# A change to a kernel

A Trainium2 kernel in raw Bass. Each change is traced through the code before it is run; then its result is given, and at the end why.

## The inputs

From the reference program:

~~~python
D_MODEL = 1024
BATCH = 1
SEQ = 256
DEPTH = 2
RMS_EPS = 1e-6
CONV_WIDTH = 4
N_BRANCH = 3
LRU_WIDTH = 1024
LRU_BLOCKS = 16
LRU_BLOCK_DIM = LRU_WIDTH // LRU_BLOCKS
LRU_C = 8.0
GDN_HEADS = 8
GDN_DK = 128
GDN_DV = 128
GDN_QK_WIDTH = GDN_HEADS * GDN_DK
GDN_V_WIDTH = GDN_HEADS * GDN_DV
GDN_CHUNK = 64
RWKV_HEADS = 16
RWKV_HD = 64
RWKV_WIDTH = RWKV_HEADS * RWKV_HD
RWKV_DECAY_RANK = 64
RWKV_ICLR_RANK = 64
RWKV_GATE_RANK = 128
RWKV_GN_EPS = 64e-5
RWKV_SIZES = (RWKV_WIDTH, RWKV_WIDTH, RWKV_WIDTH, RWKV_DECAY_RANK, RWKV_ICLR_RANK, RWKV_GATE_RANK)
RWKV_IN_WIDTH = sum(RWKV_SIZES)
RWKV_OFFSETS = tuple(sum(RWKV_SIZES[:i + 1]) for i in range(len(RWKV_SIZES) - 1))
IN_SIZES = (LRU_WIDTH, LRU_WIDTH, 2 * GDN_QK_WIDTH + GDN_V_WIDTH, GDN_V_WIDTH, GDN_HEADS, GDN_HEADS, RWKV_IN_WIDTH, N_BRANCH * D_MODEL)
IN_WIDTH = sum(IN_SIZES)
IN_OFFSETS = tuple(sum(IN_SIZES[:i + 1]) for i in range(len(IN_SIZES) - 1))
PEER_HEADS = 8
PEER_NKEYS = 128
~~~

The reference program's inputs, by name, type and shape:

~~~text
x: float32 [1, 256, 1024]
norm_mix_w: float32 [2, 1024]
norm_ffn_w: float32 [2, 1024]
final_norm_w: float32 [1024]
w_in: float32 [2, 1024, 12560]
lru_conv_w: float32 [2, 4, 1024]
lru_conv_b: float32 [2, 1024]
lru_w_a: float32 [2, 16, 64, 64]
lru_b_a: float32 [2, 1024]
lru_w_x: float32 [2, 16, 64, 64]
lru_b_x: float32 [2, 1024]
lru_lambda: float32 [2, 1024]
gdn_conv_w: float32 [2, 4, 3072]
gdn_a_log: float32 [2, 8]
gdn_dt_bias: float32 [2, 8]
gdn_norm_w: float32 [2, 128]
rwkv_mu: float32 [2, 3328]
rwkv_w0: float32 [2, 1024]
rwkv_w_up: float32 [2, 64, 1024]
rwkv_a0: float32 [2, 1024]
rwkv_a_up: float32 [2, 64, 1024]
rwkv_g_up: float32 [2, 128, 1024]
rwkv_k_k: float32 [2, 1024]
rwkv_k_a: float32 [2, 1024]
rwkv_r_k: float32 [2, 16, 64]
rwkv_lnx_w: float32 [2, 1024]
rwkv_lnx_b: float32 [2, 1024]
merge_b: float32 [2, 3072]
p_lru: float32 [2, 1024, 1024]
p_gdn: float32 [2, 1024, 1024]
p_rwkv: float32 [2, 1024, 1024]
w_out: float32 [2, 1024, 1024]
peer_wq: float32 [2, 1024, 2048]
peer_keys: float32 [2, 8, 2, 128, 128]
peer_u: float32 [2, 16384, 1024]
peer_v: float32 [2, 16384, 1024]
~~~

## The kernel

This version passes the check below. Parts that the changes do not touch are left out, as marked.

~~~python
import math
from contextlib import ExitStack
import concourse.bass as bass
from concourse import mybir
F32 = mybir.dt.float32
U32 = mybir.dt.uint32
F32R = mybir.dt.float32r
ALU = mybir.AluOpType
ACT = mybir.ActivationFunctionType
AX = mybir.AxisListType
P = 128
T = 256
D = 1024
KT = D // P
NB = T // P
# ... lines 16 to 20 left out
CH = 64
# ... lines 22 to 35 left out
        self.sem, self.book, self.name, self.looped, self.n = sem, book, name, looped, 0
# ... lines 37 to 42 left out
    def one(self, label=None):
        self.n += 1
        if label:
            self.book[self.name, label] = self.n
        return 1
# ... lines 48 to 52 left out
    def at(self, label, i=0):
        return (i + 1) * self.per() + self.index(label) if self.looped else self.index(label)
# ... lines 55 to 63 left out
def _program(nc, ctx, A, out, book):
# ... lines 65 to 81 left out
        at = sum(n for other, n in CONST_COLS[:[x for x, _ in CONST_COLS].index(name)])
# ... lines 83 to 88 left out
    after = const("after")
# ... lines 90 to 98 left out
        return nc.alloc_sbuf_tensor_at(name, [P, *shape], F32, offset=arena_at + 4 * at)
    x_parts = split_pair("x_parts", MIXER, 2, KT, T)
    w_parts = split_pair("w_parts", MIXER + 2 * KT * T, 2, 2, KT * P)
# ... lines 102 to 108 stand in the diff
    class Region:
        def __init__(self, at):
            self.at_ = at
# ... lines 112 to 123 left out
    xn = base(KT, T)
    PEER = base.at_
    ya, yb, yc = base(KT, T), base(KT, T), base(KT, T)
# ... lines 127 to 135 left out
    def rmsnorm(tag, w, dst, ahead=None):
        V, E, S, G = steps(tag + "_vec"), steps(tag + "_pe"), steps(tag + "_act"), steps(tag + "_pool")
        r = Region(BRANCH)
        sq, hw, rs, root = r(KT, T), r(KT, T), r(T), r(1)
# ... lines 140 to 142 left out
        with nc.Block() as block:
# ... lines 144 to 148 left out
            def _(v):
                for k in range(0, KT // 2, 2):
                    v.tensor_tensor(sq[:, k:k + 2], h[:, k:k + 2], h[:, k:k + 2], ALU.mult).then_inc(V.sem, V.one(f"sq{k}"))
# ... lines 152 to 159 left out
            def _(te):
                turn(te, banks[1], 3)
                for n, k in enumerate((0, 2, 4, 6)):
                    te.wait_ge(*((V.sem, V.at(f"sq{k}")) if k < KT // 2 else (S.sem, S.at(f"sq{k}"))))
# ... lines 164 to 169 left out
            def _(a):
                for k in range(KT // 2, KT, 2):
                    a.activation(sq[:, k:k + 2], h[:, k:k + 2], ACT.Square).then_inc(S.sem, S.one(f"sq{k}"))
                for k in range(KT):
                    a.activation(hw[:, k], h[:, k], ACT.Copy, scale=w[:, k:k + 1]).then_inc(S.sem, S.one("hw"))
# ... lines 175 to 185 left out
    def project(te, ps, slot, x=None, ks=range(KT)):
# ... lines 187 to 190 left out
    class Split:
# ... lines 192 to 194 left out
        def cols(self, half):
            return slice(half * KT * P // 2, (half + 1) * KT * P // 2)
        def round(self, a, raw, n, parity, halves=(0, 1)):
            for half in halves:
                a.wait_ge(self.used, 2 * n + half + 1)
                a.activation(f32r(w_parts[:, 0, parity, self.cols(half)]), raw[:, self.cols(half)], ACT.Copy).then_inc(self.high, 1)
        def rest(self, v, raw, n, parity, halves=(0, 1)):
            for half in halves:
                v.wait_ge(self.high, 2 * n + half + 1)
                v.tensor_tensor(f32r(w_parts[:, 1, parity, self.cols(half)]), raw[:, self.cols(half)],
                                w_parts[:, 0, parity, self.cols(half)], ALU.subtract).then_inc(self.low, 1)
        def free(self, sp, n):
            sp.wait_ge(self.low, 2 * n + 2)
        def project(self, te, ps, n, parity, part, x_parts=x_parts):
# ... lines 209 to 220 left out
        def skip(self, engine, sem, n, tiles, prime=0):
            engine.wait_ge(sem, prime + 2 * n)
            engine.sem_inc(sem, 2 * tiles)
    def softplus_exp(a, S, x, e, tag):
        a.activation(e, x, ACT.Abs).then_inc(S.sem, S.one())
        a.wait_ge(S.sem, S.now())
        a.activation(e, e, ACT.Exp, scale=-1.0).then_inc(S.sem, S.one(tag + "_e"))
# ... lines 228 to 245 left out
    class Lru:
# ... lines 247 to 255 left out
        def tensor(self, te, between):
            S, E = self.S, self.E
            te.wait_ge(self.pload, 32)
            for k in range(KT):
                if k >= 2:
                    te.wait_ge(S.sem, S.at(f"i{k - 2}"))
                te.matmul(banks[4 + k % 2][:, 0:T], self.wax[:, k, 0, :], yb[:, k, :], start=True, stop=True)\
                    .then_inc(E.sem, E.one(f"r{k}"))
                te.matmul(banks[6 + k % 2][:, 0:T], self.wax[:, k, 1, :], yb[:, k, :], start=True, stop=True)\
                    .then_inc(E.sem, E.one(f"i{k}"))
                between(k)
# ... lines 267 to 270 left out
        def scalar(self, a, tile, between):
            V, S, E, par, c, rr, aa, bb = self.V, self.S, self.E, self.par, self.c, self.rr, self.aa, self.bb
            for k in range(KT):
                a.wait_ge(E.sem, E.at(f"r{k}"))
                a.activation(rr[:, k, :], banks[4 + k % 2][:, 0:T], ACT.Sigmoid, bias=par[:, k, c["ba"]:c["ba"] + 1])\
                    .then_inc(S.sem, S.one(f"r{k}"))
                a.wait_ge(E.sem, E.at(f"i{k}"))
# ... lines 278 to 298 stand in the diff
        def vector_first(self, v):
            V, S, lam_n = self.V, self.S, self.small[0]
            v.wait_ge(self.pload, 32)
# ... lines 302 to 306 left out
        def vector(self, v, tile, between):
            V, S, rr, ii, aa, bb = self.V, self.S, self.rr, self.ii, self.aa, self.bb
            spl = self.small[4]
            for k in range(KT):
                v.wait_ge(S.sem, S.at(f"i{k}"))
# ... lines 312 to 334 stand in the diff
                    .then_inc(V.sem, V.one("scan"))
            v.wait_ge(V.sem, V.now())
            v.wait_ge(S.sem, S.at("gelu"))
            v.tensor_tensor(ya, ya, rr, ALU.mult).then_inc(V.sem, V.one("ya"))
# ... lines 339 to 341 left out
    def invert64_pe(te, E, S, V, G, i, NLM, T_, TT, X, bX, bY, bYT, fill, whole=False):
# ... lines 343 to 348 left out
        for lev in range(1, N_LEVELS):
# ... lines 350 to 353 left out
            blocks(bX, NLM[:, lev - 1], T_).then_inc(E.sem, E.one(f"{t}X"))
            fill(lev, 0)
            te.wait_ge(S.sem, S.at(f"{t}X", i))
# ... lines 357 to 359 left out
            if whole or lev < N_LEVELS - 1:
                blocks(bY, TT, X).then_inc(E.sem, E.one(f"{t}Y"))
            blocks(bYT, X, TT).then_inc(E.sem, E.one(f"{t}YT"))
            fill(lev, 1)
    def invert64_act(a, E, S, i, X, bX, fill):
        for lev in range(1, N_LEVELS):
            a.wait_ge(E.sem, E.at(f"inv{lev}X", i))
            a.activation(X, bX[:, 0:4 * CH].rearrange("p (m c) -> p m c", m=4), ACT.Copy).then_inc(S.sem, S.one(f"inv{lev}X"))
            fill(lev)
    def invert64_vec(v, E, V, i, T_, TT, bY, bYT, fill, whole=None):
# ... lines 370 to 394 left out
    def gdn_first_loads(sp, l):
        sp.dma_start(gdn_made.wab, A["gdn_ab"][l]).then_inc(gdn_params, 16)
# ... lines 397 to 428 left out
    def rwkv_phase(l):
        NI = KT
        VA, SA, EA = steps("rwA_vec", True), steps("rwA_act", True), steps("rwA_pe", True)
        V, S, E, G = steps("rwB_vec", True), steps("rwB_act", True), steps("rwB_pe", True), steps("rwB_pool", True)
        VF, SF, EF = steps("rwF_vec", True), steps("rwF_act", True), steps("rwF_pe", True)
        W = Split("rw")
        x_high, x_low = lsem("rw_x_high"), lsem("rw_x_low")
# ... lines 436 to 438 left out
        V0, S0, E0 = steps("rw0_vec"), steps("rw0_act"), steps("rw0_pe")
# ... lines 440 to 449 left out
        Z = r_(3, T)
        WA, SG = r_(T), r_(T)
        (kkr, sq, sg, cs, cm, Pm, Pp, Pi, rs, aa, kk, kf, kp, rk, nb, NBt, KH, bv, gt, y) = (r_(T) for _ in range(20))
# ... lines 453 to 457 left out
        T_, TT, X = r_(4, CH), r_(4, CH), r_(4, CH)
# ... lines 459 to 462 left out
        ends = r_(4)
# ... lines 464 to 467 left out
        b2, b3, b4, b5, b6, b7 = banks[2:8]
# ... lines 469 to 474 left out
        with nc.Block() as block:
# ... lines 476 to 511 left out
            def pe_piece(te, i, j, first=False):
                s, part = divmod(j, 4)
                if part == 0:
                    if s == 2:
                        te.wait_ge(VA.sem, VA.at("shift0", i))
                    elif not first:
                        te.wait_ge(*((SF.sem, SF.at("f0", i - 1)) if s == 0 else (VF.sem, VF.at("tap3", i - 1))))
                W.project(te, ps_in[s], tile("rkv"[s], i), parity("rkv"[s]), part)
# ... lines 520 to 525 left out
                te.wait_ge(VA.sem, VA.at("sq", i))
# ... lines 527 to 553 left out
                v.tensor_tensor(sq, kkr, kkr, ALU.mult).then_inc(VA.sem, VA.one("sq"))
# ... lines 555 to 600 left out
            def act_round(a, i, *whats, halves=(0, 1)):
                for what in whats:
                    s = "rkv".find(what)
                    a.wait_ge(loaded[s] if s >= 0 else loaded_f[int(what[1])], 16 * i + 16)
                    W.round(a, ring[:, s if s >= 0 else F_SLOT + int(what[1])], tile(what, i), parity(what), halves)
            def vec_rest(v, i, what, halves=(0, 1)):
                s = "rkv".find(what)
                W.rest(v, ring[:, s if s >= 0 else F_SLOT + int(what[1])], tile(what, i), parity(what), halves)
            def act_side(a, i, n):
# ... lines 610 to 615 left out
                elif n == 1:
                    a.activation(yb[:, i], f_bank[n], ACT.Identity, bias=lru_par[:, i, lc["cb"]:lc["cb"] + 1],
                                 scale=lru_par[:, i, lc["w3"]:lc["w3"] + 1]).then_inc(SF.sem, SF.one("f1"))
# ... lines 619 to 974 left out
            def _(v):
                for n, k in enumerate(range(0, KT, KT // 2)):
                    v.wait_ge(x_high, n + 1)
                    v.tensor_tensor(f32r(x_parts[:, 1, k:k + KT // 2]), xn[:, k:k + KT // 2], x_parts[:, 0, k:k + KT // 2], ALU.subtract)\
                        .then_inc(x_low, 1)
# ... lines 980 to 1028 left out
    def gdn_phase(l):
        NI = 4
        VA, SA, EA = steps("gdA_vec", True), steps("gdA_act", True), steps("gdA_pe")
        W = Split("gd")
        V, S, E, G = steps("gdB_vec", True), steps("gdB_act", True), steps("gdB_pe", True), steps("gdB_pool", True)
        VG, EG = steps("gdG_vec", True), steps("gdG_pe", True)
        V0, S0, E0 = steps("gd0_vec"), steps("gd0_act"), steps("gd0_pe")
# ... lines 1036 to 1038 left out
        par, nw, wab, rows = gdn_made.par, gdn_made.nw, gdn_made.wab, gdn_made.rows
        ab = r_(NB, 16)
# ... lines 1041 to 1043 left out
        Z = r_(8, T)
# ... lines 1045 to 1051 left out
        sq = Region(r_.at_)(4, T)
        NLM = r_(5, 4, CH)
        T_, TT, X = r_(4, CH), r_(4, CH), r_(4, CH)
# ... lines 1055 to 1057 left out
        O = r_(NB, 2, P)
        O4 = O.rearrange("p b h c -> p (b h) c")
        assert r_.at_ <= GDN_ROOM
        b2, b3, b4, b5, b6, b7 = banks[2:8]
        four = lambda b: b[:, :].rearrange("p (m c) -> p m c", m=4)
        qs = Z[:, 0:2].rearrange("p h (b c) -> p (h b) c", b=NB)
        ks = Z[:, 2:4].rearrange("p h (b c) -> p (h b) c", b=NB)
        bc4 = lambda x: x.unsqueeze(1).to_broadcast([P, 4, P])
        with nc.Block() as block:
            @block.sync
            def _(sp):
                for s in range(4, 8):
                    sp.wait_ge(EA.sem, EA.at(f"z{s - 4}"))
# ... lines 1071 to 1077 stand in the diff
                        tile_g(sp, l, i - 1, 3)
                    for n in range(3):
                        sp.wait_ge(EG.sem, EG.before(f"g{n}", i))
                        tile_g(sp, l, i, n)
                    for s in range(4, 8):
                        W.free(sp, 8 * i + s - 4)
# ... lines 1084 to 1086 left out
                for s in range(4):
                    W.free(sp, 8 * NI + s - 4)
# ... lines 1089 to 1094 left out
            def pe_piece(te, i, s, parts=range(4), first=False):
                for part in parts:
                    if part == 0:
                        if first:
                            te.wait_ge(loaded[s % 4], 16 * (s // 4) + 16)
                        if s >= 2:
                            te.wait_ge(VA.sem, VA.at(f"tap3_{s - 2}", i))
                        elif not first:
                            te.wait_ge(VG.sem, VG.at(f"g{s + 1}", i - 1))
                    if first:
                        mm = project(te, ps_a[s], s % 4, ks=range(2 * part, 2 * part + 2))
                        if part == 3:
                            mm.then_inc(EA.sem, EA.one(f"z{s}"))
                    else:
                        W.project(te, ps_a[s], 8 * i + s, s % 2, part)
            def act_round(a, i, s):
                a.wait_ge(loaded[s % 4], 32 * i + 16 * (s // 4) + 16)
                W.round(a, ring[:, s % 4], 8 * i + s, s % 2)
            def vec_rest(v, i, s):
                W.rest(v, ring[:, s % 4], 8 * i + s, s % 2)
            def pe_side(te, i, n, more):
# ... lines 1116 to 1126 left out
                project(te, ps_g[n], 4 + n, (ya, yc)[n // 2]).then_inc(EG.sem, EG.one(f"g{n}"))
# ... lines 1128 to 1131 left out
            def act_piece(a, i, s, first=False):
# ... lines 1133 to 1135 left out
                if first:
                    a.wait_ge(EA.sem, EA.at(f"z{s}"))
                else:
                    W.done(a, 8 * i + s)
                if s < 6:
                    w3 = par[:, 2 * i + s % 2, 4 * (s // 2) + 3:4 * (s // 2) + 4]
                    a.activation(Z[:, s, :], ps_a[s], ACT.Copy, scale=w3).then_inc(SA.sem, SA.one(f"z{s}"))
                else:
                    a.activation(Z[:, s, :], ps_a[s], ACT.Copy).then_inc(SA.sem, SA.one(f"z{s}"))
            def vec_piece(v, i, s):
# ... lines 1146 to 1148 left out
                for sh in (1, 2, 3):
# ... lines 1150 to 1152 left out
                    v.scalar_tensor_tensor(Z[:, s, sh:T], ps_a[s][:, 0:T - sh], par[:, 2 * i + s % 2, tap:tap + 1],
                                           Z[:, s, sh:T], ALU.mult, ALU.add).then_inc(VA.sem, VA.one(f"tap{sh}_{s}"))
            def pe_body(te, i, more):
# ... lines 1156 to 1167 left out
                te.wait_ge(V.sem, V.at("sq", i))
# ... lines 1169 to 1229 left out
                mm.then_inc(E.sem, E.one("S"))
# ... lines 1231 to 1233 left out
                te.wait_ge(S.sem, S.at("S", i))
# ... lines 1235 to 1250 left out
                for hh in range(2):
                    for b in range(NB):
# ... lines 1253 to 1259 left out
            def _(te):
                te.wait_ge(pload, 64)
                E.prime(te)
# ... lines 1263 to 1279 stand in the diff
                    pe_piece(te, 0, s, first=True)
                te.wait_ge(S0.sem, S0.at("erev"))
                te.wait_ge(lru.V.sem, lru.V.at("ya"))
# ... lines 1283 to 1285 left out
            def act_body(a, i, more):
                def fill(n):
                    if more and n < 7:
                        act_round(a, i + 1, n + 1)
                    if more:
                        act_piece(a, i + 1, n)
# ... lines 1292 to 1304 stand in the diff
                a.activation(DT, DT, ACT.Exp).then_inc(S.sem, S.one("DT"))
                a.activation(eg, four(b4), ACT.Exp).then_inc(S.sem, S.one("eg"))
                a.wait_ge(E.sem, E.at("vT", i))
                for q in range(4):
                    a.activation(Vt[:, q], four(b7)[:, q], ACT.Copy, scale=st[:, 1, q:q + 1]).then_inc(S.sem, S.one("Vt"))
                a.wait_ge(E.sem, E.at("kT", i))
                for q in range(4):
                    a.activation(Kt[:, q], four(b6)[:, q], ACT.Copy, scale=st[:, 3, q:q + 1]).then_inc(S.sem, S.one("Kt"))
# ... lines 1313 to 1315 left out
                invert64_act(a, E, S, i, X, b5, fill)
                a.wait_ge(E.sem, E.at("inv6X", i))
                a.activation(X[64:128], b5[64:128, 0:4 * CH].rearrange("p (m c) -> p m c", m=4), ACT.Copy).then_inc(S.sem, S.one("inv6X"))
# ... lines 1319 to 1322 left out
                a.wait_ge(E.sem, E.at("S", i))
                a.activation(St, two(b4), ACT.Copy).then_inc(S.sem, S.one("S"))
# ... lines 1325 to 1330 left out
                a.activation(O[:, 1], two(b2), ACT.Copy).then_inc(S.sem, S.one("O1"))
                a.wait_ge(V.sem, V.at("var", i))
                a.activation(va4, va4, ACT.Sqrt).then_inc(S.sem, S.one("sd"))
                S.end()
                if more:
                    SA.end()
# ... lines 1337 to 1343 stand in the diff
                        a.wait_ge(S0.sem, S0.at("ab"))
                        a.activation(GA[:, 1].rearrange("p (h b) -> p h b", b=NB), ab[:, :, 8:16].rearrange("p b h -> p h b"),
                                     ACT.Sigmoid).then_inc(S0.sem, S0.one("beta"))
                        a.wait_ge(V0.sem, V0.at("al"))
                        softplus_exp(a, S0, al, e0, "sp")
                    if k == KT + 1:
                        a.wait_ge(E0.sem, E0.at("gc"))
                        a.activation(GA[:, 2], b3[:, 0:16], ACT.Copy).then_inc(S0.sem, S0.one())
                        a.activation(GA[:, 3], b3[:, 16:32], ACT.Exp).then_inc(S0.sem, S0.one("erev"))
                a.wait_ge(pload, 64)
                a.activation(ea, rows[:, 0], ACT.Exp).then_inc(S0.sem, S0.one("ea"))
# ... lines 1355 to 1357 left out
                a.sem_inc(W.high, 16)
# ... lines 1359 to 1364 left out
            def vec_body(v, i, more):
                def fill(n):
                    if more and 0 < n < 7:
                        vec_rest(v, i + 1, n + 1)
# ... lines 1369 to 1372 left out
                VG.begin()
                V.begin()
                v.wait_ge(S.sem, S.before("Kt", i))
# ... lines 1376 to 1385 stand in the diff
                v.wait_ge(S.sem, S.at("rs", i))
                v.reciprocal(rs, rs).then_inc(V.sem, V.one())
                v.wait_ge(V.sem, V.now(i))
# ... lines 1389 to 1394 left out
                v.tensor_tensor(KN, ks, four(b2), ALU.mult).then_inc(V.sem, V.one("KN"))
# ... lines 1396 to 1440 left out
                v.tensor_reduce(va4, eg, AX.X, ALU.add).then_inc(V.sem, V.one())
# ... lines 1442 to 1448 left out
                v.scalar_tensor_tensor(yb[:, bass.ds(2 * i, 2)], b3[:, :].rearrange("p (h t) -> p h t", h=2), nw, GZ, ALU.mult, ALU.mult)\
# ... lines 1450 to 1452 left out
                VG.end()
                if more:
                    VA.end()
# ... lines 1456 to 1462 stand in the diff
                        v.wait_ge(S0.sem, S0.at("sp_e"))
                        v.wait_ge(V0.sem, V0.now())
                        softplus_log(v, V0, al, e0, z0, z1, m0, e0)
                        v.wait_ge(V0.sem, V0.now())
                        v.scalar_tensor_tensor(GA[:, 0].rearrange("p (h b) -> p h b", b=NB), m0, -1.0, ea, ALU.mult, ALU.mult)\
                            .then_inc(V0.sem, V0.one("g"))
                        v.wait_ge(S0.sem, S0.at("beta"))
# ... lines 1470 to 1475 left out
                lru.vector(v, lambda s: vec_piece(v, 0, s), between)
                VA.end()
                v.wait_ge(EA.sem, EA.at("z7"))
                v.sem_inc(W.low, 16)
# ... lines 1480 to 1498 left out
    def merge_phase(l):
        V, V2, S = steps("mg_vec"), steps("wo_vec"), steps("mg_act")
        E, V0 = steps("mg_pe"), steps("mg0_vec")
        y_high, y_low = lsem("mg_y_high"), lsem("mg_y_low")
        W = Split("mg")
# ... lines 1504 to 1508 left out
        with nc.Block() as block:
# ... lines 1510 to 1521 left out
            def _(te):
                te.sem_inc(W.used, W.PRIME)
                for s in range(PLAIN):
                    te.wait_ge(merge_loaded[s], 16)
                    project(te, banks[s][:, 0:T], s, yb).then_inc(E.sem, E.one(f"z{s}"))
# ... lines 1527 to 1540 left out
            def act_round(a, n):
                s = n + PLAIN
                a.wait_ge((merge_loaded if s < KT else merge_loaded_out)[s % 4], 16 * (s % KT // 4) + 16)
                W.round(a, ring[:, slot(n)], n, n % 2)
            def vec_rest(v, n):
                W.rest(v, ring[:, slot(n)], n, n % 2)
            @block.scalar
            def _(a):
                for n in range(2):
                    a.activation(f32r(x_parts[:, 0, some(n)]), yb[:, some(n)], ACT.Copy).then_inc(y_high, 1)
# ... lines 1551 to 1626 left out
        V, S, E = steps("tk_vec"), steps("tk_act"), steps("tk_pe")
# ... lines 1628 to 1793 left out
    def peer_gate_phase(l):
        NG = T // 4
        FIRST = 4
# ... lines 1797 to 1799 left out
        cols = lambda r: (oh2a, oh2a, oh2b, oh2b)[r % 4][:, 4 * (r % 2):4 * (r % 2) + 4]
# ... lines 1801 to 1805 left out
        with nc.Block() as block:
            @block.vector
            def _(v):
                def one_hots(i, r):
                    v.wait_ge(made, FIRST + 8 * i + r - 3)
                    v.tensor_tensor(cols(r), keys, of_tokens(slot2, i, r), ALU.is_equal).then_inc(cols_vec, 1)
# ... lines 1812 to 1850 left out
            def _(a_):
                def weigh(i, r):
                    a_.wait_ge(cols_vec, FIRST + 8 * i + r + 1)
                    for u in range(4):
                        a_.activation(cols(r)[:, u], cols(r)[:, u], ACT.Copy, scale=slotg[:, bass.ds(32 * i + 4 * r + u, 1)]).then_inc(cols_act, 1)
                def group(i, r):
                    if not last(i, r, 2):
                        weigh(i, r + 2)
                    a_.wait_ge(made, FIRST + 8 * i + r + 1)
                    a_.activation(GATES[:, 0:FIRST_EARLY, tokens(i, r)], by_key(r)[:, 0:FIRST_EARLY], ACT.Copy).then_inc(moved, 1)
                    if r % 4 == 3:
                        n = r // 4
                        a_.wait_ge(tile_done, FIRST + 2 * i + n + 1)
                        a_.activation(kept[:, bass.ds(2 * i + n, 1)], banks[4 + n][:, 0:T].unsqueeze(1), ACT.Gelu_apprx_tanh).then_inc(tile_out, 1)
                for x in (cols_act, moved, tile_out):
                    a_.sem_inc(x, FIRST)
                a_.wait_ge(made, FIRST)
                weigh(0, 0)
                weigh(0, 1)
                groups_of(a_, NG // 8, 1, 8, group)
                a_.wait_ge(moved, FIRST + NG)
                a_.wait_ge(tile_out, FIRST + KEPT)
# ... lines 1873 to 1881 left out
    def peer_expert_phase(l):
        FIRST = 4
        UJ = 4
# ... lines 1885 to 1891 stand in the diff
        ybanks = banks[4:8]
        y_out = arena[:, 0:4 * H].rearrange("p (n c) -> p n c", n=4)
        base = {"kept": 0, "early": NA, "new": NA + NE}
        column = {"kept": 0, "early": FIRST_EARLY, "new": KEPT}
        half = lambda n: slice(n * H, (n + 1) * H)
        ends = lambda a, r, ahead: isinstance(a, int) and a + r + ahead >= NU
        def of(a, r):
            return bass.ds(a + r, 1)
        first = lambda kind, a, r: kind == "kept" and isinstance(a, int) and a + r == 0
        NX = KT // UJ
        with nc.Block() as block:
            @block.sync
            def _(sp):
                def value(kind, a, r):
                    sp.wait_ge(v_low, FIRST + 2 * (base[kind] + a + r) - 2)
# ... lines 1907 to 1912 left out
                def new_step(a, r):
                    value("new", a, r)
                    if not ends(a, r, 2):
                        sp.wait_ge(u_low, FIRST + 2 * (a + r) + 2)
                        key(a, r + 2)
                groups_from(sp, NA // UJ - 1, UJ, kept_step)
                for r in range(UJ):
                    kept_step(NA - UJ, r)
                    if r % 2 == 0:
                        sp.wait_ge(gated, FIRST + NA - UJ)
                        key(0, r // 2)
                groups_of(sp, NE // UJ, UJ, UJ, lambda a, r: value("early", a, r))
# ... lines 1925 to 1927 left out
            def _(te):
                def product(ps, w_hi, w_lo, x_hi, x_lo, start, stop, **kw):
                    te.matmul(ps, f32r(w_hi), f32r(x_hi), start=start, stop=False, **kw)
                    te.matmul(ps, f32r(w_hi), f32r(x_lo), start=False, stop=False, **kw)
                    return te.matmul(ps, f32r(w_lo), f32r(x_hi), start=False, stop=stop, **kw)
                def with_u(a, r):
                    for k in range(KT):
# ... lines 1935 to 1941 stand in the diff
                    s, p = r % 2, base[kind] + a + r
                    te.wait_ge(a_low, FIRST + p + 1)
                    for dh in range(2):
                        te.wait_ge(v_low, FIRST + 2 * p + 1 + dh)
                        for b in range(NB):
                            tok = slice(b * P, (b + 1) * P)
                            mm = product(ybanks[2 * dh + b][:, :], act_high[:, s, tok], act_low[:, s, tok],
                                         v_hi[s][:, half(dh)], v_lo[s][:, half(dh)], first(kind, a, r), False, skip_group_check=True)
                        mm.then_inc(mixed, 1)
                def early_step(a, r):
                    if isinstance(a, int) and a + r == NE - 2:
                        te.wait_ge(x_low, KT)
                    if isinstance(a, int) and a + r >= NE - 2:
                        with_u(0, a + r - (NE - 2))
# ... lines 1956 to 1960 left out
                te.sem_inc(hidden, FIRST)
# ... lines 1962 to 1966 left out
                for dh in range(2):
                    te.wait_ge(out_vec, dh + 1)
                    te.wait_ge(out_act, dh + 1)
                    for d in range(KT // 2 * dh, KT // 2 * (dh + 1)):
# ... lines 1971 to 1973 left out
                        if d % 2:
                            mm.then_inc(turned, 1)
            @block.scalar
            def _(a_):
                def high_u(a, r):
                    a_.wait_ge(u_in[r % 2], 8 * a + 16 * (r // 2) + 16)
                    for n in range(2):
                        a_.wait_ge(hidden, FIRST + 2 * (a + r) + n - 1)
                        a_.activation(f32r(u_hi[:, half(n)]), u_raw[:, r % 2, half(n)], ACT.Copy).then_inc(u_high, 1)
                def high_v(kind, a, r, halves=range(2)):
                    p = base[kind] + a + r
                    a_.wait_ge(v_in[r % 2], 8 * (base[kind] + a) + 16 * (r // 2) + 16)
                    for n in halves:
                        a_.wait_ge(mixed, FIRST + 2 * p + n - 3)
                        a_.activation(f32r(v_hi[r % 2][:, half(n)]), v_raw[:, r % 2, half(n)], ACT.Copy).then_inc(v_high, 1)
                def high_act(kind, a, r):
                    p, s = base[kind] + a + r, r % 2
                    a_.wait_ge(mixed, FIRST + 2 * p - 2)
                    a_.activation(f32r(act_high[:, s]), act[s] if kind != "early" else GATES[:, of(FIRST_EARLY + a, r)].rearrange("p j t -> p (j t)"), ACT.Copy)\
                        .then_inc(a_high, 1)
                def kept_step(a, r):
                    at = 1 if first("kept", a, r) else 0
                    high_v("kept", a, r, range(at))
                    a_.wait_ge(gated, FIRST + a + r + 1)
                    high_act("kept", a, r)
                    high_v("kept", a, r, range(at, 2))
                def high_x(a, r):
                    a_.activation(f32r(xhigh[:, of(a, r)]), xf[:, of(a, r)], ACT.Copy).then_inc(x_high, 1)
# ... lines 2002 to 2005 left out
                def early_step(a, r):
                    high_act("early", a, r)
                    high_v("early", a, r)
# ... lines 2009 to 2017 stand in the diff
                    high_act("new", a, r)
                    high_v("new", a, r)
                for x in (u_high, v_high, gelu, a_high, x_high):
                    a_.sem_inc(x, FIRST)
                a_.wait_ge(mixed, FIRST)
                a_.wait_ge(hidden, FIRST)
                groups_from(a_, NA // UJ, UJ, kept_step)
                groups_from(a_, NX, UJ, split_step)
                for a in range(KT, NE, UJ):
                    for r in range(UJ):
                        early_step(a, r)
                groups_of(a_, NU // UJ, UJ, UJ, new_step)
                a_.wait_ge(gated, FIRST + NA + NU)
                for dh in range(2):
                    a_.wait_ge(mixed, FIRST + 2 * NK - 1 + dh)
                    a_.activation(y_out[:, 2 * dh + 1], ybanks[2 * dh + 1][:, :], ACT.Copy).then_inc(out_act, 1)
            @block.vector
            def _(v):
                def low_u(a, r):
                    for n in range(2):
                        v.wait_ge(u_high, FIRST + 2 * (a + r) + n + 1)
                        v.tensor_tensor(f32r(u_lo[:, half(n)]), u_raw[:, r % 2, half(n)], u_hi[:, half(n)], ALU.subtract).then_inc(u_low, 1)
                def low_v(kind, a, r, halves=range(2)):
                    for n in halves:
                        v.wait_ge(v_high, FIRST + 2 * (base[kind] + a + r) + n + 1)
                        v.tensor_tensor(f32r(v_lo[r % 2][:, half(n)]), v_raw[:, r % 2, half(n)], v_hi[r % 2][:, half(n)], ALU.subtract)\
                            .then_inc(v_low, 1)
                def low_act(kind, a, r):
                    s = r % 2
                    v.wait_ge(a_high, FIRST + base[kind] + a + r + 1)
                    v.tensor_tensor(f32r(act_low[:, s]), act[s] if kind != "early" else GATES[:, of(FIRST_EARLY + a, r)].rearrange("p j t -> p (j t)"),
                                    act_high[:, s], ALU.subtract).then_inc(a_low, 1)
                def kept_step(a, r):
                    v.wait_ge(a_low, FIRST + a + r - 1)
                    v.tensor_tensor(act[r % 2].unsqueeze(1), kept[:, of(a, r)], GATES[:, of(a, r)], ALU.mult).then_inc(gated, 1)
# ... lines 2053 to 2056 left out
                def low_x(a, r):
                    v.wait_ge(x_high, FIRST + a + r + 1)
                    v.tensor_tensor(f32r(xlow[:, of(a, r)]), xf[:, of(a, r)], xhigh[:, of(a, r)], ALU.subtract).then_inc(x_low, 1)
# ... lines 2060 to 2063 left out
                def early_step(a, r):
                    low_act("early", a, r)
                    low_v("early", a, r)
                    if isinstance(a, int) and a + r >= NE - 2:
                        low_u(0, a + r - (NE - 2))
                def new_step(a, r):
                    v.wait_ge(gelu, FIRST + a + r + 1)
                    v.tensor_tensor(act[r % 2].unsqueeze(1), act[r % 2].unsqueeze(1), GATES[:, of(KEPT + a, r)], ALU.mult).then_inc(gated, 1)
                    if not ends(a, r, 2):
# ... lines 2073 to 2085 stand in the diff
                    v.wait_ge(mixed, FIRST + 2 * NK - 1 + dh)
                    v.tensor_copy(y_out[:, 2 * dh], ybanks[2 * dh][:, :]).then_inc(out_vec, 1)
                for n, y in enumerate(banks[0:KT // 2]):
                    v.wait_ge(turned, n + 1)
                    v.tensor_tensor(h[:, 2 * n:2 * n + 2], h[:, 2 * n:2 * n + 2], y[:, :].rearrange("p (d t) -> p d t", d=2), ALU.add)\
                        .then_inc(added, 1)
                v.wait_ge(added, KT // 2)
    final = Steps(sem("final_out"), book, "final", False)
    with nc.Fori(0, L, hint_back_edge=True) as l:
        with nc.sbuf_tensor("zg", [P, 3, KT, T], F32) as zg, nc.sbuf_tensor("ring", [P, 8, KT * P], F32) as ring, \
                nc.sbuf_tensor("made_of_shapes64", [P, 9, CH], F32) as consts64:
            ident64, rmask64, lmask64 = consts64[:, 0], consts64[:, 1:3], consts64[:, 3:9]
            rmsnorm("mixnorm", norm_w[:, 2 * l], xn, lambda sp: rwkv_first_tiles(sp, l))
            rwkv_phase(l)
            gdn_phase(l)
            merge_phase(l)
        peer_at = -(-nc.sbuf_base // 32) * 32
        with nc.sbuf_tensor("peer_area", [P, 62 * 256], F32):
# ... lines 2104 to 2111 stand in the diff
            slot_cols = (slot1, slot2, slotg)
            ring = place("ring2", 19456, 8, KT * P)
            oh1, oh2a = place("onehot_rows", 19456, 16, NK), place("onehot_cols", 27648, 8, NK)
            v_parts = place("v_parts", 18432, 2, 2, KT * P)
            v_raw = place("v_raw", 34816, 2, KT * P)
            kept = place("kept", 43008, KEPT, T)
            u_raw, u_parts = place("u_raw", 43008, 2, KT * P), place("u_parts", 51200, 2, KT * P)
            act_high, act_low = place("act_high", 59392, 2, T), place("act_low", 61440, 2, T)
            oh2b = place("onehot_cols2", 59392, 8, NK)
            rmsnorm("ffnnorm", norm_w[:, 2 * l + 1], xf[:, :], lambda sp: query_first_loads(sp, l))
# ... lines 2122 to 2125 left out
    rmsnorm("outnorm", norm_w[:, 2 * L], xn)
    with nc.Block() as block:
        @block.sync
        def _(sp):
            sp.dma_start(out, xn).then_inc(final.sem, 16)
# ... lines 2131 to 2157 left out
    at = 0
# ... lines 2159 to 2219 left out
~~~

## The check

Each version is built for the chip and then run in the instruction-level simulator with its race detector on. The run must end, and the outputs must be finite and agree with the reference within bounds. A version can fail by a data race, a semaphore race, a deadlock, NaN or inf, wrong values, a read of memory that it has not written, or a refusal by the build. The simulator fills memory that was never written with NaN and refuses most reads of bytes that still belong to an earlier tile.

## Change 1, to the kernel above

~~~diff
--- before.py
+++ after.py
@@ -102,7 +102,7 @@
     f32r = lambda ap: ap.bitcast(F32R)
     banks = [ctx.enter_context(nc.psum_tensor(f"bank{i}", [P, 512], F32)) for i in range(8)]
     ex = [sem("ex_" + n) for n in ("u_high", "u_low", "v_high", "v_low", "hidden", "gelu", "gated", "a_high", "a_low", "mixed",
-                                   "added", "x_high", "x_low", "out_vec", "out_act", "turned")]
+                                   "added", "summed", "x_high", "x_low", "out_vec", "out_act", "turned")]
     u_in = [sem(f"ex_u_in{s}") for s in range(2)]
     v_in = [sem(f"ex_v_in{s}") for s in range(2)]
     expert_sems = ex + u_in + v_in
@@ -278,21 +278,21 @@
                 a.activation(self.ii[:, k, :], banks[6 + k % 2][:, 0:T], ACT.Sigmoid, bias=par[:, k, c["bx"]:c["bx"] + 1])\
                     .then_inc(S.sem, S.one(f"i{k}"))
                 between(k)
-            tile(0)
             between(KT)
             a.wait_ge(V.sem, V.at("nla"))
             a.activation(bb, rr, ACT.Tanh).then_inc(S.sem, S.one("tanh"))
+            tile(0)
+            a.activation(aa, rr, ACT.Exp, scale=-1.0).then_inc(S.sem, S.one("a"))
             tile(1)
-            a.activation(aa, rr, ACT.Exp, scale=-1.0).then_inc(S.sem, S.one("a"))
-            tile(2)
             a.wait_ge(S.sem, S.now())
             a.activation(rr, rr, ACT.Exp, scale=-2.0).then_inc(S.sem, S.one("a2"))
-            tile(3)
+            tile(2)
             between(KT + 1)
             a.wait_ge(V.sem, V.at("b2"))
             a.activation(bb, bb, ACT.Sqrt).then_inc(S.sem, S.one("b"))
+            tile(3)
+            a.activation(ya, ya, ACT.Gelu_apprx_tanh).then_inc(S.sem, S.one("gelu"))
             tile(4)
-            a.activation(ya, ya, ACT.Gelu_apprx_tanh).then_inc(S.sem, S.one("gelu"))
             tile(5)
             tile(6)
             tile(7)
@@ -312,23 +312,24 @@
                 v.tensor_scalar(rr[:, k, :], rr[:, k, :], spl[:, k:k + 1], LRU_C, ALU.mult, ALU.mult)\
                     .then_inc(V.sem, V.one("nla"))
                 between(k)
+            v.tensor_tensor(ii, ii, yb, ALU.mult).then_inc(V.sem, V.one("ix"))
+            between(KT)
             tile(0)
-            between(KT)
-            v.tensor_tensor(ii, ii, yb, ALU.mult).then_inc(V.sem, V.one("ix"))
             tile(1)
-            tile(2)
             v.wait_ge(S.sem, S.at("a2"))
             v.scalar_tensor_tensor(bb, rr, 1.0, bb, ALU.add, ALU.mult).then_inc(V.sem, V.one("b2"))
-            tile(3)
+            tile(2)
             v.wait_ge(S.sem, S.at("b"))
             v.wait_ge(V.sem, V.now())
             for n in range(2):
                 ks = slice(n * KT // 2, (n + 1) * KT // 2)
                 v.tensor_tensor(bb[:, ks], bb[:, ks], ii[:, ks], ALU.mult).then_inc(V.sem, V.one("bx"))
                 if n == 0:
+                    tile(3)
+            for k in range(KT):
+                if k == 1:
                     tile(4)
-            for k in range(KT):
-                if k == 2:
+                if k == 3:
                     tile(5)
                 v.wait_ge(V.sem, V.now())
                 v.tensor_tensor_scan(rr[:, k, :], aa[:, k, :], bb[:, k, :], 0.0, ALU.mult, ALU.add)\
@@ -1071,7 +1072,10 @@
                     tile_a(sp, l, 0, s)
                 for i in range(1, NI):
                     for s in range(4):
-                        W.free(sp, 8 * i + s - 4)
+                        if i == 1:
+                            sp.wait_ge(EA.sem, EA.at(f"z{s + 4}"))
+                        else:
+                            W.free(sp, 8 * i + s - 4)
                         tile_a(sp, l, i, s)
                     if i > 1:
                         sp.wait_ge(EG.sem, EG.before("g3", i - 1))
@@ -1263,17 +1267,14 @@
                 EG.prime(te)
                 te.sem_inc(W.used, W.PRIME + 16)
                 def between(k):
-                    if k in (1, 2):
-                        b = k - 1
-                        for kt in range(KT):
-                            mm = te.matmul(b2[:, 16 * b:16 * b + 16], xn[:, kt, b * P:(b + 1) * P], wab[:, kt], start=(kt == 0), stop=(kt == KT - 1))
-                        if b:
-                            mm.then_inc(E0.sem, E0.one("ab"))
-                    if k in (3, 4, 5, 6):
-                        pe_piece(te, 0, 0, range(k - 3, k - 2), first=True)
+                    if k == 1:
+                        for b in range(NB):
+                            for kt in range(KT):
+                                mm = te.matmul(b2[:, 16 * b:16 * b + 16], xn[:, kt, b * P:(b + 1) * P], wab[:, kt], start=(kt == 0), stop=(kt == KT - 1))
+                        mm.then_inc(E0.sem, E0.one("ab"))
                 lru.tensor(te, between)
-                for s in range(1, 8):
-                    if s == 4:
+                for s in range(8):
+                    if s == 3:
                         te.wait_ge(V0.sem, V0.at("g"))
                         te.matmul(b3[:, 0:16], upto, GA[:, 0], start=True, stop=True)
                         te.matmul(b3[:, 16:32], after, GA[:, 0], start=True, stop=True).then_inc(E0.sem, E0.one("gc"))
@@ -1292,13 +1293,13 @@
                 if more:
                     SA.begin()
                 S.begin()
-                if more:
-                    act_round(a, i + 1, 0)
                 a.wait_ge(SA.sem, SA.at("z7", i))
                 a.wait_ge(VA.sem, VA.at("tap3_5", i))
                 a.wait_ge(V.sem, V.before("y", i))
                 a.activation(Z[:, 0:6], Z[:, 0:6], ACT.Silu).then_inc(S.sem, S.one("silu"))
                 a.activation(GZ, Z[:, 6:8], ACT.Silu).then_inc(S.sem, S.one("siluz"))
+                if more:
+                    act_round(a, i + 1, 0)
                 a.wait_ge(V.sem, V.at("rs0", i))
                 a.activation(rs, rs, ACT.Sqrt).then_inc(S.sem, S.one("rs"))
                 a.wait_ge(V.sem, V.at("DT0", i))
@@ -1337,7 +1338,7 @@
             @block.scalar
             def _(a):
                 def between(k):
-                    if k == 3:
+                    if k == 2:
                         a.wait_ge(E0.sem, E0.at("ab"))
                         a.activation(ab, b2[:, 0:32].rearrange("p (b j) -> p b j", b=NB), ACT.Copy).then_inc(S0.sem, S0.one("ab"))
                     if k == KT:
@@ -1376,10 +1377,10 @@
                 v.tensor_copy(st, GA[:, :, bass.ds(4 * i, 4)]).then_inc(V.sem, V.one("st"))
                 v.wait_ge(V.sem, V.now(i))
                 v.tensor_copy(GB, st[:, 0:2].unsqueeze(3).to_broadcast([P, 2, 4, P])).then_inc(V.sem, V.one("GB"))
+                v.wait_ge(S.sem, S.at("silu", i))
+                v.tensor_tensor(sq, Z[:, 0:4], Z[:, 0:4], ALU.mult).then_inc(V.sem, V.one("sq"))
                 if more:
                     vec_rest(v, i + 1, 0)
-                v.wait_ge(S.sem, S.at("silu", i))
-                v.tensor_tensor(sq, Z[:, 0:4], Z[:, 0:4], ALU.mult).then_inc(V.sem, V.one("sq"))
                 v.wait_ge(E.sem, E.at("ss", i))
                 v.tensor_scalar(rs, b2[:, 0:8], EPS, None, ALU.add).then_inc(V.sem, V.one("rs0"))
                 vec_side(v, i, 0)
@@ -1456,7 +1457,7 @@
             @block.vector
             def _(v):
                 def between(k):
-                    if k == 3:
+                    if k == 2:
                         v.wait_ge(S0.sem, S0.at("ab"))
                         v.tensor_tensor(al, ab[:, :, 0:8].rearrange("p b h -> p h b"), rows[:, 1], ALU.add).then_inc(V0.sem, V0.one("al"))
                     if k == KT:
@@ -1885,7 +1886,7 @@
         NA, NE, NU = KEPT, EARLY, NK - KEPT - EARLY
         H = KT * P // 2
         u_high, u_low, v_high, v_low, hidden, gelu, gated, a_high, a_low, mixed = ex[:10]
-        added, x_high, x_low, out_vec, out_act, turned = ex[10:]
+        added, summed, x_high, x_low, out_vec, out_act, turned = ex[10:]
         u_hi, u_lo = u_parts[:, 0], u_parts[:, 1]
         v_hi, v_lo = [v_parts[:, s, 0] for s in range(2)], [v_parts[:, s, 1] for s in range(2)]
         act = (slot1, slot2)
@@ -1935,7 +1936,14 @@
                         if k % (KT // 2) == 0:
                             te.wait_ge(u_low, FIRST + 2 * (a + r) + 1 + k // (KT // 2))
                         cols = slice(k * P, (k + 1) * P)
-                        mm = product(banks[r % 4][:, 0:T], u_hi[:, cols], u_lo[:, cols], xhigh[:, k], xlow[:, k], k == 0, k == KT - 1)
+                        def rests(stop=False):
+                            return te.matmul(banks[r % 4][:, T:2 * T], f32r(u_lo[:, cols]), f32r(xhigh[:, k]), start=False, stop=stop)
+                        if k == KT - 1:
+                            rests()
+                        mm = te.matmul(banks[r % 4][:, :].rearrange("p (x t) -> p x t", x=2), f32r(u_hi[:, cols]), f32r(x_both[:, :, k]),
+                                       start=(k == 0), stop=(k == KT - 1))
+                        if k < KT - 1:
+                            mm = rests()
                         if (k + 1) % (KT // 2) == 0:
                             mm.then_inc(hidden, 1)
                 def with_v(kind, a, r):
@@ -2009,9 +2017,8 @@
                     if isinstance(a, int) and a + r >= NE - 2:
                         high_u(0, a + r - (NE - 2))
                 def new_step(a, r):
-                    a_.wait_ge(hidden, FIRST + 2 * (a + r) + 2)
-                    a_.wait_ge(a_low, FIRST + NA + NE + a + r - 1)
-                    a_.activation(act[r % 2], banks[r % 4][:, 0:T], ACT.Gelu_apprx_tanh).then_inc(gelu, 1)
+                    a_.wait_ge(summed, FIRST + a + r + 1)
+                    a_.activation(act[r % 2], act[r % 2], ACT.Gelu_apprx_tanh).then_inc(gelu, 1)
                     if not ends(a, r, 2):
                         high_u(a, r + 2)
                     a_.wait_ge(gated, FIRST + NA + a + r + 1)
@@ -2073,13 +2080,19 @@
                         low_u(a, r + 2)
                     low_act("new", a, r)
                     low_v("new", a, r)
-                for x in (u_low, v_low, gated, a_low):
+                    if not ends(a, r, 1):
+                        sums(a, r + 1)
+                def sums(a, r):
+                    v.wait_ge(hidden, FIRST + 2 * (a + r) + 2)
+                    v.tensor_reduce(act[r % 2], banks[r % 4][:, :].rearrange("p (x t) -> p t x", x=2), AX.X, ALU.add).then_inc(summed, 1)
+                for x in (u_low, v_low, gated, a_low, summed):
                     v.sem_inc(x, FIRST)
                 groups_from(v, NA // UJ, UJ, kept_step)
                 groups_from(v, NX, UJ, split_step)
                 for a in range(KT, NE, UJ):
                     for r in range(UJ):
                         early_step(a, r)
+                sums(0, 0)
                 groups_of(v, NU // UJ, UJ, UJ, new_step)
                 for dh in range(2):
                     v.wait_ge(gated, FIRST + NA + NU)
@@ -2104,8 +2117,9 @@
             def place(name, at, *shape):
                 assert at + 4 * math.prod(shape) <= 62 * 1024
                 return nc.alloc_sbuf_tensor_at(name, [P, *shape], F32, offset=peer_at + at)
-            xf, xlow = place("xf", 0, KT, T), place("xlow", 0, KT, T)
-            xhigh, u_ring = place("xhigh", 8192, KT, T), place("u_ring", 8192, 2, KT * P)
+            xf, x_both = place("xf", 0, KT, T), place("x_both", 0, 2, KT, T)
+            xlow, xhigh = x_both[:, 0], x_both[:, 1]
+            u_ring = place("u_ring", 8192, 2, KT * P)
             slots = place("slots", 16384, 2, T)
             slot1, slot2 = slots[:, 0], slots[:, 1]
             slotg = place("slot_gate", 18432, T)[:, :]
~~~

### Trace

1. Hunks in order.
 - `ex` gains `summed` at index 11, giving 17 names.
 - LRU scalar: `tile` calls move later. `aa`=Exp follows tile(0), and the gelu on `ya` precedes tile(4).
 - LRU vector: `ix` and `between(KT)` precede tile(0). Tile 3 moves into the bx part, tile 4 from there into the scan part, and tile 5 later in the scan part.
 - GDN sync: for i=1, slots 0..3 wait on `EA z{s+4}` instead of `W.free`.
 - GDN PE prologue: both `ab` groups (b2 columns 0:32) run at k==1. Pieces 0..7 all follow `lru.tensor`, and the b3 matmuls come before s=3.
 - GDN scalar body: `act_round(i+1,0)` follows the silus. Prologue `ab` moves to k==2.
 - GDN vector body: `sq` precedes `vec_rest(i+1,0)`. Prologue `al` moves to k==2.
 - Expert unpack: `ex[10:]` yields 7 names.
 - `with_u`: one 512-column matmul over `x_both[:, :, k]`, plus `rests` into columns T:2T.
 - ACT `new_step`: waits `summed`, with in-place gelu on `act`. The `hidden` and `a_low` waits go.
 - Vector: `sums` is added, `summed` is primed, and `sums(0, 0)` comes first.
 - Placement: `x_both` at 0, with `xlow` and `xhigh` as its halves.

2. `ex`: ten names, then added, summed, x_high, x_low, out_vec, out_act, turned. `ex[10:]` has exactly seven targets. `expert_sems = ex + ...` includes the new one. The clearing code is left out but acts on a list that now holds `summed`.

3. LRU data order. Can `rr` be overwritten while Exp still reads it? `a.wait_ge(S.sem, S.now())` stands after "a" and before "a2", so tanh and "a" are complete. On the vector side, `ix` reads `ii` after the k loop waited on i0..i7. `b2` waits on a2, and bx follows `v.wait_ge(V.sem, V.now())`, which counts both ix and b2. The scans wait on V.now() each time, and at k=0 that covers both bx halves. The gelu of `ya` is still awaited before the "ya" product.

4. Does the prologue deadlock? PE runs k=0 and k=1, then ab, then k=2 waiting on i0. ACT reaches between(2) after i2, and ab is already issued. Vector between(2) waits on S0 ab, which ACT gives, and then makes `al`. ACT between(KT) needs al, which is present. Vector between(KT) needs sp_e, then makes g, and then needs beta.
 - z0 and z1 need no taps. ACT has passed tanh (nla done) and does tile 0, "a", tile 1, a2.
 - Vector does tile 0, tile 1, b2. PE z2 needs tap3_0, which is done.
 - PE at s=3 needs g, which is done, and makes gc. z3 needs tap3_1, also done.
 - ACT tile 2 needs z2; between(KT+1) needs gc; Sqrt needs b2. All are available. Vector tile 2 then needs SA z2, which precedes Sqrt on ACT.
 - ACT tile 3 needs z3; vector does bx and tile 3. z4 needs tap3_2, z5 needs tap3_3, z6 needs tap3_4 (vector at k==1), z7 needs tap3_5 (k==3). Each is earlier than its consumer. No cycle.

5. The two ab groups share b2 columns 0:16 and 16:32. The second group's start clears the bank's bits, but the first group is already finished, and the PSUM page of the Trainium skill says only bits, not data, are cleared. ACT reads after the last matmul's increment, and MATMULs complete in program order. Vector reads `rows` after S0 ab, which follows PE's `pload` 64.

6. GDN loads. At i=1, s=0 the load overwrites slot 0, which holds tile 4 of i=0. Who reads it? Only `project(te, ps_a[4], 0, ...)`, with `mm.then_inc(EA.sem, EA.one("z4"))` on the last part. SP waits for exactly that. s=3 waits on z7, whose slot is 3. Could the new increment meet PE's wait for 32 on `loaded[0]`? That wait is for tile 4 and precedes z4, so the third DMA starts after it. `act_round(1,0)` waits 32+0+16=48, i.e. three DMAs. At s=4, `W.free(12-4=8)` wants low>=18: 16 from the prime and 2 from tile 8. The old wait for s=0 was low>=10, met only by the prime of 16, which vector gives after its own wait on z7. It closes.

7. GDN body swap. Vector: GB, wait silu, sq, vec_rest (waits high), wait ss. ACT: silus, act_round(i+1,0), then wait rs0. Vector issues sq before asking for high, and act_round needs only `used` and `loaded`. If PE wants piece 0 of i+1 before ss, both parts come before vector waits on ss. If PE wants sq first, it exists. The moved pair itself closes no cycle either way. Steps on V and S keep their labels; `high` and `low` are separate semaphores.

8. `x_both` layout. [2, 8, 256] fp32 is 16384 bytes at 0. Half 0 is bytes 0..8191 (`xlow`, as before), half 1 is 8192..16383 (`xhigh`, as before). `slots` starts at 16384. The writers `high_x` and `low_x` write f32r through slices of this tensor, and PE waits `x_low` at KT, each `x_low` following its `x_high`.

9. `with_u` arithmetic. The big matmul puts hi·xlow in columns 0:256 and hi·xhigh in 256:512. `rests` adds lo·xhigh to 256:512. The sum of the halves equals the three old products. At k=0 the start matmul covers all 512 columns before `rests` with start=False. At k=7 `rests` goes first, and the whole-bank matmul carries stop. The output is 512 fp32, one bank, and the moving size of 512 is the stated limit. Increments of `hidden`: at k=3 on `rests`, at k=7 on the large one, so two per step as before. The last instruction of each half carries it, so reuse of `u_hi` and `u_lo` remains guarded.

10. `sums`. It reads banks[r%4] as [P,256,2] from PSUM and writes fp32 [P,256] in SBUF: one PSUM input, legal on VectorE. It waits `FIRST + 2(a+r)+2`, both halves of that step. For r=3 the call is sums(a,4): bank 0, act[0], and hidden of a+4. The last group skips through `ends(a, r, 1)`, as the existing ahead-2 test does. `summed` reaches FIRST+n+1 after step n, matching ACT's wait.

11. Bank reuse: may PE write bank n%4 for step n+4 before sums(n) has read it? sums(n) → summed → gelu(n) → vector's `gelu` wait in new_step(n) → low_u(n+4) in new_step(n+2) → PE's `u_low` wait. Ordered by semaphores. A neighbouring step uses a different bank, so no collision.

12. `act` reuse: sums(n+1) overwrites act[(n+1)%2], last read by high_act(n-1) on ACT and low_act(n-1) on vector. ACT's read is covered by vector's wait on a_high of step n. The read by low_act(n-1) is a vector instruction, and the removed `a_low` wait covered it. Is it still ordered? low_act(n-1) precedes sums(n) in the vector queue. sums(n) increments `summed`, ACT's gelu(n) waits for it, and vector waits for gelu(n) before new_step(n), hence before sums(n+1). VectorE is strict FIFO, and the DRAIN rule has the pipe empty before the next operation, so sums(n)'s completion follows low_act(n-1). This path leans on that ordering rather than on a_low itself. For sums(0,0), the early steps' a_high waits rest on `mixed`, which PE raised after a_low of the kept steps.

13. Expert deadlock. sums(n+1) waits for hidden of n+1, which needs u_low(n+1), issued by vector in new_step(n-1), or in early_step for n+1 ≤ 1. ACT's high_u(n+2) waits on the same product. high_v(n) precedes gelu(n+1) on ACT, so vector's low_v(n) before sums(n+1) is satisfied. PE's `new_step` is left out, but the new waits ask only for products already fed.

14. Weighing. No cycle, value mismatch or illegal operand was found. The riskiest new access is sums writing `act` with the a_low wait gone, closed by `a_.wait_ge(summed, FIRST + a + r + 1)` followed by vector's `gelu` wait. Remaining doubts are how the detector treats that same-engine path, a group check on the half-bank `rests`, and hidden aliases of LRU temporaries. The forecast is a pass.

Verdict before the run: it passes the check (chance of passing: 82 in 100).

### Result

The version passed the check. It also gave the right result on a Trainium2 chip.

## Why change 1 passed

A near version deadlocked:

~~~text
DeadlockException: Deadlock detected!
simulate(): machine quiescent with 40 timeline(s) still parked — deadlock:
  core 0 I-10855: parked on SemWait { wait: SyncWait { sync_type: semaphore, id: 207, ant_name: Some("gd_w_low"), wait_mode: sem_ge_imm, wait_value: Some(18), wait_reg: None }, receive_overhead_ns: 0 }
  core 0 I-10914: parked on SemWait { wait: SyncWait { sync_type: semaphore, id: 208, ant_name: Some("gd_w_used"), wait_mode: sem_ge_reg, wait_value: None, wait_reg: Some("Activation_tmp_4319") }, receive_overhead_ns: 4 }
[cut]
~~~

From that version to this one:

~~~diff
--- before.py
+++ after.py
@@ -1299,4 +1299,6 @@
                 a.activation(Z[:, 0:6], Z[:, 0:6], ACT.Silu).then_inc(S.sem, S.one("silu"))
                 a.activation(GZ, Z[:, 6:8], ACT.Silu).then_inc(S.sem, S.one("siluz"))
+                if more:
+                    act_round(a, i + 1, 0)
                 a.wait_ge(V.sem, V.at("rs0", i))
                 a.activation(rs, rs, ACT.Sqrt).then_inc(S.sem, S.one("rs"))
@@ -1378,4 +1380,6 @@
                 v.wait_ge(S.sem, S.at("silu", i))
                 v.tensor_tensor(sq, Z[:, 0:4], Z[:, 0:4], ALU.mult).then_inc(V.sem, V.one("sq"))
+                if more:
+                    vec_rest(v, i + 1, 0)
                 v.wait_ge(E.sem, E.at("ss", i))
                 v.tensor_scalar(rs, b2[:, 0:8], EPS, None, ALU.add).then_inc(V.sem, V.one("rs0"))
~~~

The most easily broken point is the move of the first split tile behind the norm work. In this version ACT runs `act_round(a, i + 1, 0)` after both Silus, and the vector engine runs `vec_rest(v, i + 1, 0)` after `sq` and before its wait on `ss`.

The near version drops both calls instead of moving them. For the body's i = 0, SP's i = 1, that is tile 8. `W.high` and `W.low` are primed with 16 and each tile adds 2. SP's `W.free(sp, 8 * i + s - 4)` at s = 4 is `W.free(sp, 8)`, which waits for 2·8+2 = 18. That is the parked wait on `gd_w_low`, value 18. Tile 9 cannot stand in: its rounding lifts `high` to 18 only, while its first `rest` asks for 2·9+1 = 19, so `low` stays at 16.

The other parked wait, on `gd_w_used` with a register value, is likely ACT's `W.done(a, 8 * i + s)` in `act_piece`, for tile 8. It starves because PE cannot finish the missing tile; PE's own wait is left out. The rule comes from the code: the waits are absolute counts by tile number, so each split tile needs its round and its rest exactly once. Here the pair is kept, and ACT's half needs nothing that vector issues after `sq`.

The trace in hindsight. Steps 6 and 7 decided it. Step 6 counted low>=18 as "16 from the prime and 2 from tile 8", the very wait that parked in the near version, and step 7 showed that the moved pair closes no cycle.

Step 12 is false where it says "the DRAIN rule has the pipe empty before the next operation": the Trainium skill's VectorE page says that a next operation which is not held starts earlier. The `mixed` waits do not replace it, since `FIRST + 2 * p - 2` covers only steps up to p-2. In the printed lines the order of the `act` reuse rests on the increment of `summed` by sums(n), issued after low_act(n-1), then ACT's `summed` wait and vector's `gelu` wait; PE's `new_step` is left out.

Step 13 rested on a left-out PE `new_step`. The pass settles the doubts of step 14 on the detector and the group check for this run.

To carry over. When a split tile's round and rest calls are moved in a pipeline whose waits are computed from the tile number, check that each split tile still gets exactly one of each, and that both come before any wait for something that their consumer does only after using that tile.
